# Restricting the GLA intra-chunk attention scores and their causal mask to the two diagonal chunk blocks of each 128-token tile

A Trainium2 kernel in raw Bass, reviewed for correctness before it was run.

## The reference

~~~python
import jax, jax.numpy as jnp
from jax import lax
import numpy as np
D_MODEL = 1024
BATCH = 1
SEQ = 2048
DEPTH = 1
CHUNK = 64
EPS = 1e-6
GLA_HEADS = 4
GLA_DK = 64
GLA_DV = 128
GLA_LOWRANK = 16
GLA_GATE_NORM = 16.0
GLA_QK = GLA_HEADS * GLA_DK
GLA_V = GLA_HEADS * GLA_DV
SWA_HEADS = 8
SWA_KV_HEADS = 2
SWA_HD = 64
SWA_WINDOW = 128
SWA_WIN_CHUNKS = max(1, SWA_WINDOW // CHUNK)
SWA_Q = SWA_HEADS * SWA_HD
SWA_KV = SWA_KV_HEADS * SWA_HD
MIX_WIDTH = GLA_V + SWA_Q
IN_SPLITS = (GLA_QK, GLA_QK, GLA_V, GLA_V, GLA_LOWRANK, SWA_Q, SWA_KV, SWA_KV)
IN_WIDTH = 2 * GLA_QK + 2 * GLA_V + GLA_LOWRANK + SWA_Q + 2 * SWA_KV
N_GROUPS = 4
EXP_PER_GROUP = 8
N_EXPERTS = N_GROUPS * EXP_PER_GROUP
TOP_K = 2
D_FF_EXPERT = 512
MOE_BLOCK = 256
kernel_name = "hymba_gla_swa_sink_hmoe_block"
def rms_norm(x, w):
    xf = x.astype(jnp.float32)
    y = xf * lax.rsqrt(jnp.mean(xf * xf, axis=-1, keepdims=True) + EPS)
    return (y * w.astype(jnp.float32)).astype(x.dtype)
def gla_chunked(q, k, v, log_a):
    B, S, H, dk = q.shape
    nC = S // CHUNK
    f32 = jnp.float32
    def to_chunks(t):
        return t.reshape(B, nC, CHUNK, H, t.shape[-1]).transpose(0, 3, 1, 2, 4).astype(f32)
    qc = to_chunks(q) * (dk ** -0.5)
    kc = to_chunks(k)
    vc = to_chunks(v)
    b = jnp.cumsum(to_chunks(log_a), axis=3)
    b_last = b[:, :, :, -1:]
    q_dec = qc * jnp.exp(b)
    k_inv = kc * jnp.exp(-b)
    k_end = kc * jnp.exp(b_last - b)
    causal = jnp.tril(jnp.ones((CHUNK, CHUNK), dtype=bool))
    att = jnp.einsum('bhnik,bhnjk->bhnij', q_dec, k_inv)
    att = jnp.where(causal, att, 0.0)
    o_intra = jnp.einsum('bhnij,bhnjv->bhniv', att, vc)
    d_state = jnp.einsum('bhnjk,bhnjv->bhnkv', k_end, vc)
    decay = jnp.exp(b_last[:, :, :, 0])
    def step(state, inp):
        dec, ds = inp
        return dec[..., None] * state + ds, state
    s0 = jnp.zeros((B, H, dk, vc.shape[-1]), f32)
    _, s_in = lax.scan(step, s0, (jnp.moveaxis(decay, 2, 0), jnp.moveaxis(d_state, 2, 0)))
    s_in = jnp.moveaxis(s_in, 0, 2)
    o_inter = jnp.einsum('bhnik,bhnkv->bhniv', q_dec, s_in)
    o = o_intra + o_inter
    return o.transpose(0, 2, 3, 1, 4).reshape(B, S, H, vc.shape[-1])
def swa_sink_alibi(q, k, v, sinks):
    B, S, Hq, d = q.shape
    Hkv = k.shape[2]
    R = Hq // Hkv
    nC = S // CHUNK
    W = SWA_WIN_CHUNKS
    qc = q.reshape(B, nC, CHUNK, Hkv, R, d)
    def band(t):
        tc = t.reshape(B, nC, CHUNK, Hkv, d)
        tp = jnp.pad(tc, ((0, 0), (W - 1, 0), (0, 0), (0, 0), (0, 0)))
        return jnp.concatenate([tp[:, w:w + nC] for w in range(W)], axis=2)
    kb = band(k)
    vb = band(v)
    s = jnp.einsum('bnigrd,bnjgd->bngrij', qc, kb, preferred_element_type=jnp.float32) * (d ** -0.5)
    i = jnp.arange(CHUNK)[:, None]
    j = jnp.arange(W * CHUNK)[None, :]
    dist = jnp.abs(i + (W - 1) * CHUNK - j).astype(jnp.float32)
    slopes = (2.0 ** (-8.0 * (jnp.arange(Hq, dtype=jnp.float32) + 1.0) / Hq)).reshape(Hkv, R)
    s = s - slopes[:, :, None, None] * dist
    valid = (jnp.arange(nC)[:, None] - (W - 1) + j // CHUNK) >= 0
    s = jnp.where(valid[None, :, None, None, None, :], s, -jnp.inf)
    sink = jnp.broadcast_to(sinks.astype(jnp.float32).reshape(1, 1, Hkv, R, 1, 1), s.shape[:-1] + (1,))
    p = jax.nn.softmax(jnp.concatenate([s, sink], axis=-1), axis=-1)[..., :-1]
    o = jnp.einsum('bngrij,bnjgd->bnigrd', p.astype(v.dtype), vb)
    return o.reshape(B, S, Hq * d)
def token_mixer(u, w_in, b_in, gla_w_a2, gla_b_a2, gla_norm_w, swa_sinks, w_out):
    B, S, _ = u.shape
    z = u @ w_in + b_in
    points = [int(p) for p in np.cumsum(IN_SPLITS)[:-1]]
    q_a, k_a, v_a, g_a, lr_a, q_b, k_b, v_b = jnp.split(z, points, axis=-1)
    log_a = jax.nn.log_sigmoid((lr_a @ gla_w_a2 + gla_b_a2).astype(jnp.float32)) / GLA_GATE_NORM
    o_a = gla_chunked(q_a.reshape(B, S, GLA_HEADS, GLA_DK), k_a.reshape(B, S, GLA_HEADS, GLA_DK),
                      v_a.reshape(B, S, GLA_HEADS, GLA_DV), log_a.reshape(B, S, GLA_HEADS, GLA_DK))
    o_a = o_a * lax.rsqrt(jnp.mean(o_a * o_a, axis=-1, keepdims=True) + EPS) * gla_norm_w.astype(jnp.float32)
    o_a = (o_a * jax.nn.silu(g_a.reshape(B, S, GLA_HEADS, GLA_DV).astype(jnp.float32)))
    o_a = o_a.reshape(B, S, GLA_V).astype(u.dtype)
    o_b = swa_sink_alibi(q_b.reshape(B, S, SWA_HEADS, SWA_HD), k_b.reshape(B, S, SWA_KV_HEADS, SWA_HD),
                         v_b.reshape(B, S, SWA_KV_HEADS, SWA_HD), swa_sinks).astype(u.dtype)
    return jnp.concatenate([o_a, o_b], axis=-1) @ w_out
def hier_moe(u, w_group, b_group, w_router, b_router, w_gate, w_up, w_down):
    B, S, D = u.shape
    T = B * S
    A = T * TOP_K
    hf = u.reshape(T, D)
    gp = jax.nn.softmax((hf @ w_group).astype(jnp.float32) + b_group.astype(jnp.float32), axis=-1)
    g_w, g_idx = lax.top_k(gp, 1)
    el = ((hf @ w_router).astype(jnp.float32) + b_router.astype(jnp.float32)).reshape(T, N_GROUPS, EXP_PER_GROUP)
    el = jnp.take_along_axis(el, g_idx[:, :, None], axis=1)[:, 0]
    e_val, e_idx = lax.top_k(el, TOP_K)
    gate = jax.nn.softmax(e_val, axis=-1) * g_w
    eid = (g_idx * EXP_PER_GROUP + e_idx).reshape(A)
    order = jnp.argsort(eid)
    eid_s = eid[order]
    tok_s = order // TOP_K
    gate_s = gate.reshape(A)[order]
    sizes = jnp.bincount(eid, length=N_EXPERTS)
    start = jnp.cumsum(sizes) - sizes
    psizes = (sizes + MOE_BLOCK - 1) // MOE_BLOCK * MOE_BLOCK
    pend = jnp.cumsum(psizes)
    pstart = pend - psizes
    dest = pstart[eid_s] + jnp.arange(A) - start[eid_s]
    n_blocks = -(-A // MOE_BLOCK) + N_EXPERTS
    x_pad = jnp.zeros((n_blocks * MOE_BLOCK, D), hf.dtype).at[dest].set(hf[tok_s])
    blk_e = jnp.minimum(jnp.searchsorted(pend, jnp.arange(n_blocks) * MOE_BLOCK, side='right'), N_EXPERTS - 1)
    def expert_block(args):
        xb, e = args
        return (jax.nn.silu(xb @ w_gate[e]) * (xb @ w_up[e])) @ w_down[e]
    y_pad = lax.map(expert_block, (x_pad.reshape(n_blocks, MOE_BLOCK, D), blk_e)).reshape(-1, D)
    y = y_pad[dest] * gate_s[:, None].astype(y_pad.dtype)
    out = jnp.zeros((T, D), y.dtype).at[tok_s].add(y)
    return out.reshape(B, S, D)
def setup_inputs(seed: int = 0) -> dict:
    key = jax.random.key(seed)
    ks = jax.random.split(key, 20)
    f32 = jnp.float32
    L, D = DEPTH, D_MODEL
    nrm = lambda k, shape, s: jax.random.normal(k, shape, f32) * s
    return {
        "x": jax.random.normal(ks[0], (BATCH, SEQ, D), f32),
        "norm1_w": 1.0 + nrm(ks[1], (L, D), 0.02),
        "w_in": nrm(ks[2], (L, D, IN_WIDTH), D ** -0.5),
        "b_in": nrm(ks[3], (L, IN_WIDTH), 0.01),
        "gla_w_a2": nrm(ks[4], (L, GLA_LOWRANK, GLA_QK), GLA_LOWRANK ** -0.5),
        "gla_b_a2": nrm(ks[5], (L, GLA_QK), 0.1),
        "gla_norm_w": 1.0 + nrm(ks[6], (L, GLA_DV), 0.02),
        "swa_sinks": nrm(ks[7], (L, SWA_HEADS), 0.5),
        "w_out": nrm(ks[8], (L, MIX_WIDTH, D), MIX_WIDTH ** -0.5),
        "norm2_w": 1.0 + nrm(ks[9], (L, D), 0.02),
        "w_group": nrm(ks[10], (L, D, N_GROUPS), D ** -0.5),
        "b_group": nrm(ks[11], (L, N_GROUPS), 0.01),
        "w_router": nrm(ks[12], (L, D, N_EXPERTS), D ** -0.5),
        "b_router": nrm(ks[13], (L, N_EXPERTS), 0.01),
        "w_gate": nrm(ks[14], (L, N_EXPERTS, D, D_FF_EXPERT), D ** -0.5),
        "w_up": nrm(ks[15], (L, N_EXPERTS, D, D_FF_EXPERT), D ** -0.5),
        "w_down": nrm(ks[16], (L, N_EXPERTS, D_FF_EXPERT, D), D_FF_EXPERT ** -0.5),
        "final_norm_w": 1.0 + nrm(ks[17], (D,), 0.02),
    }
def reference(x, norm1_w, w_in, b_in, gla_w_a2, gla_b_a2, gla_norm_w, swa_sinks, w_out, norm2_w,
              w_group, b_group, w_router, b_router, w_gate, w_up, w_down, final_norm_w):
    h = x
    for l in range(DEPTH):
        h = h + token_mixer(rms_norm(h, norm1_w[l]), w_in[l], b_in[l], gla_w_a2[l], gla_b_a2[l],
                            gla_norm_w[l], swa_sinks[l], w_out[l])
        h = h + hier_moe(rms_norm(h, norm2_w[l]), w_group[l], b_group[l], w_router[l], b_router[l],
                         w_gate[l], w_up[l], w_down[l])
    return rms_norm(h, final_norm_w)
_drawn_inputs = setup_inputs
def setup_inputs(seed=0):
    import zlib
    import numpy as np
    out = dict(_drawn_inputs(seed))
    spreads = {}
    factors = {'b_in': 2.802,
     'gla_norm_w': 3.571,
     'swa_sinks': 27.568,
     'b_group': 18.276,
     'b_router': 4.728,
     'final_norm_w': 8.285,
     'norm2_w': 3.578}
    for name, (base, spread) in spreads.items():
        noise = np.random.default_rng([zlib.crc32(name.encode()), seed]).standard_normal(out[name].shape)
        drawn = base * np.exp(spread * noise) if base else spread * noise
        out[name] = __import__('jax').numpy.asarray(drawn.astype(out[name].dtype))
    for name, factor in factors.items():
        out[name] = (out[name] * factor).astype(out[name].dtype)
    return out
~~~

## The kernel before

This version passed the check below.

Parts that the change does not touch are left out, as marked.

~~~python
from contextlib import ExitStack
import concourse.bass as bass
import numpy as np
from concourse import mybir
F32 = mybir.dt.float32
BF16 = mybir.dt.bfloat16
I32 = mybir.dt.int32
ALU = mybir.AluOpType
ACT = mybir.ActivationFunctionType
AX = mybir.AxisListType
P = 128
SEQ, D = 2048, 1024
NT = SEQ // P
KD = D // P
CHUNK = 64
EPS = 1e-6
HA, DK, DV, LOWRANK = 4, 64, 128, 16
HB, HD = 8, 64
WK = P + CHUNK
QKA, VA = HA * DK, HA * DV
NEG = -1.0e30
C_QK, C_V, C_G, C_LR, C_QB = 0, 2 * QKA, 2 * QKA + VA, 2 * QKA + 2 * VA, 2 * QKA + 2 * VA + LOWRANK
C_KB = C_QB + HB * HD
C_VB = C_KB + 2 * HD
IN_W = C_VB + 2 * HD
S_QB, S_KB, S_VB, S_LR = C_LR, C_LR + HB * HD, C_LR + HB * HD + 2 * HD, IN_W - LOWRANK
NG, EPG = 4, 8
NE = NG * EPG
NR = NG + NE
FF = 512
KF = FF // P
CAP = 256
MAIN = 160
NOV = 25
NSLOT = (NE + NOV) * CAP
TAIL = 32
SPARE = 2 * P
WIDTHS = (P, P + TAIL // 2, MAIN)
def wait(eng, sem, n):
    if not (isinstance(n, int) and n <= 0):
        eng.wait_ge(sem, n)
def wait_apart(eng, rider, *waits):
    waits = [(sem, n if isinstance(n, int) else eng.compute_val(n)) for sem, n in waits
             if not (isinstance(n, int) and n <= 0)]
    eng.wait_ge(*rider)
    for sem, n in waits:
        eng.wait_ge(sem, n)
CREDIT = 16
class Semaphores:
    def __init__(self, nc, ctx):
        self.made, self.nc, self.ctx = {}, nc, ctx
    def __call__(self, name):
        if name not in self.made:
            self.made[name] = self.ctx.enter_context(self.nc.semaphore(name))
        return self.made[name]
JOBS = [
    ("qk", 0, {"qk_ready": (1, 1)}), ("qdki", 1, {"qdkiT_ready": (1, 1)}),
    ("u2Ta", 2, {"u2T_ready": (2, 1)}), ("u2Tb", 2, {"u2T_ready": (2, 2)}),
    ("att0", 1, {"att_ready": (2, 1)}), ("att1", 1, {"att_ready": (2, 2)}),
    ("dS0", 1, {"Smid_ready": (1, 1)}),
    ("dS1", 1, {"S_ready": (1, 1)}), ("router", 2, {"logits_ready": (1, 1)}),
    ("v", 0, {"v_ready": (1, 1)}),
    ("pTp", 1, {"pT_ready": (3, 1)}), ("pTc0", 1, {"pT_ready": (3, 2)}),
    ("pTc1", 1, {"pT_ready": (3, 3)}), ("g", 0, {"g_ready": (1, 1)}),
    ("og0", 1, {"og_taken": (2, 1)}), ("og1", 1, {"og_taken": (2, 2)}),
    ("ob0", 1, {"ob_taken": (2, 1)}), ("ob1", 1, {"ob_taken": (2, 2)}),
    ("kv", 0, {"kblr_taken": (1, 1), "vb_ready": (1, 1)}), ("mixAT", 1, {"mixAT_taken": (1, 1)}),
    ("la", 0, {"ls_ready": (1, 1)}), ("qb", 0, {"qbT_ready": (1, 1)}),
    ("xTa", -1, {"uT_ready": (2, 2)}), ("xTb", -1, {"uT_ready": (2, 2)}),
    ("wo0", 1, {"h_ready": (2, 1)}), ("wo1", 1, {"h_ready": (2, 2)}),
    ("s0", 0, {"s_taken": (4, 1)}), ("s1", 0, {"s_taken": (4, 2)}),
    ("s2", 0, {"s_taken": (4, 3)}), ("s3", 0, {"s_taken": (4, 4)}),
    ("bb", 0, {"decays_ready": (1, 1)}), ("bl", 0, {"dec_ready": (1, 1)}),
]
INDEX = {name: k for k, (name, _, _) in enumerate(JOBS)}
def mixer(nc, sem, bank, A, C, scratch, ctx):
    def sb(name, shape, dt=F32):
        return ctx.enter_context(nc.sbuf_tensor(name, shape, dt))
    w_in = sb("w_in_sb", [P, KD, IN_W])
    w_out = sb("w_out_sb", [P, KD, D])
    b_tm = sb("b_tm", [P, C_LR + 2 * HD + LOWRANK])
    b_fm = sb("b_fm", [P, 5])
    norm1 = sb("norm1_sb", [P, KD])
    gnorm = sb("gnorm_sb", [P, DV])
    w_a2 = sb("w_a2_sb", [LOWRANK + 1, QKA])
    sinks = sb("sinks_sb", [P, HB])
    w_r = sb("w_r_sb", [P, KD, NR])
    b_r = sb("b_r_sb", [P, NR])
    alibi = sb("alibi", [P, HB, WK])
    cums = sb("cums", [P, 2, P])
    cind = sb("cind", [P, 2])
    causal = sb("causal", [P, P], I32)
    neghalf = sb("neghalf", [P, HA])
    x = sb("x_sb", [P, D])
    h = sb("h_sb", [P, 2, D])
    xT = sb("xT_in", [P, KD, P])
    ones = sb("ones_row", [P, P])
    diag = sb("rstd_diag", [P, P])
    v2 = sb("v2_sb", [P, D])
    junk = sb("junk", [P, D], BF16)
    uT = sb("uT", [P, KD, P])
    u2T = sb("u2T", [P, KD, P])
    ss = sb("ss", [P, 16])
    qk = sb("qk_sb", [P, 2 * QKA])
    v = sb("v_sb", [P, 2, VA])
    g = sb("g_sb", [P, VA])
    gm = sb("gm", [P, VA])
    lrT = sb("lrT", [LOWRANK + 1, P])
    ls = la_t = sb("la_t", [P, QKA])
    g_t = sb("g_t", [P, VA])
    E = sb("decays", [P, 3, QKA])
    dec = sb("dec", [P, 4])
    qd = sb("qd", [P, QKA])
    ki = sb("ki", [P, QKA])
    ke = sb("ke", [P, QKA])
    qdkiT = sb("qdkiT", [P, 4, P])
    attm = sb("attm", [P, HA, P])
    S = sb("S", [P, 2, 2, DV])
    Smid = sb("Smid", [P, 2, DV])
    mixA = sb("mixA", [P, VA])
    mixT = sb("mixT", [P, KD, P])
    qbT = sb("qbT", [P, 4, P])
    kb = sb("kb_sb", [P, 2, WK])
    vb = sb("vb_sb", [P, 2, 2 * HD + LOWRANK])
    vlo = sb("vlo", [CHUNK, 2 * HD])
    sc = sb("sc", [P, HB, WK])
    pp = g_t[:, :].rearrange("p (h j) -> p h j", h=HB)
# ... lines 128 to 134 left out
    def loads(sp):
# ... lines 136 to 154 left out
        for dst, src in [(sinks[:, :], A["swa_sinks"].to_broadcast([P, HB])),
                         (gnorm[:, :], A["gla_norm_w"].to_broadcast([P, DV])),
                         (cums[:, :, :], A["c_cums"]), (cind[:, :], A["c_cind"]),
                         (causal[:, :], A["c_causal"]),
                         (alibi[:, :, :], A["c_alibi"])]:
            sp.dma_start(dst, src).then_inc(sem("late_consts"), 16)
# ... lines 161 to 178 left out
    FIRST, CONSTS, LATE, W_OUT = 5 * 16, 5 * 16, 6 * 16, 7 * 16
# ... lines 180 to 182 left out
    def sp_iter(sp, i, par):
        if not isinstance(i, int) or 1 <= i < NT - 1:
            wait_apart(sp, rider, (sem("ss1_ready"), i + 1))
            nxt = i + 1 if isinstance(i, int) else (i + 1) & (NT - 1)
            sp.dma_start(x[:, :], tile_rows(A["x"], nxt)).then_inc(sem("x_loaded"), 16)
            wait_apart(sp, rider, (sem("uT_ready"), 2 * i + 2))
            src = A["x_t"][nxt] if isinstance(nxt, int) else A["x_t"][bass.ds(nxt, 1)].rearrange("o p k q -> p (o k) q")
            sp.dma_start(xT[:, :, :], src).then_inc(sem("xT_loaded"), 16)
        if not isinstance(i, int) or i < NT:
            if isinstance(i, int) and i == 1:
                clear_spare(sp)
            wait_apart(sp, rider, (sem("h_stored"), 16 * (i - 1)),
                       (sem("v2_ready"), i - 1))
            sp.dma_start(h[:, par, :], tile_rows(A["x"], i)).then_inc(sem("xr_loaded"), 16)
        if not isinstance(i, int) or 1 <= i <= NT:
            wait_apart(sp, rider, (sem("h_ready"), 2 * i))
            sp.dma_start(tile_rows(scratch["h"], i - 1), h[:, 1 - par, :]).then_inc(sem("h_stored"), 16)
            wait_apart(sp, rider, (sem("v2_ready"), i))
            sp.dma_start(tile_rows(scratch["v2"], i - 1), v2[:, :]).then_inc(sem("v2_stored"), 16)
    def runs(k, i):
        lag = JOBS[k][1]
        return not isinstance(i, int) or 0 <= i - lag < NT + (lag < 0)
    def bank_free(k, i):
        j, it = k, i
        for _ in range(12):
# ... lines 208 to 210 left out
            if isinstance(it, int) and it < -1:
                return []
            if runs(j, it):
                name, lag, taken = JOBS[j]
                return [(sem(s), (it - lag) * per + nth) for s, (per, nth) in taken.items()]
        return []
    def pe_iter(pe, i, par):
        bk = {name: bank[k % 8] for k, (name, _, _) in enumerate(JOBS)}
        def on(name):
            k = INDEX[name]
            if not runs(k, i):
                return False
            for s, n in bank_free(k, i):
                wait(pe, s, n)
            return True
        def transposes(name, src, n):
            for c in range(n):
                m = pe.transpose(bk[name][:, c * P:(c + 1) * P], src(c), ident)
            m.then_inc(sem(name + "_done"), 1)
        def project(name, lo, hi, col=0, stop_inc=True):
            for k in range(KD):
                m = pe.matmul(bk[name][:, col:col + hi - lo], uT[:, k, :], w_in[:, k, lo:hi],
                              start=k == 0, stop=k == KD - 1)
            return m
        def project_T(name, lo, hi, col):
            for k in range(KD):
                m = pe.matmul(bk[name][0:hi - lo, col:col + P], w_in[:, k, lo:hi], uT[:, k, :],
                              start=k == 0, stop=k == KD - 1)
            return m
        def transpose_x(t):
            wait(pe, sem("diag_ready"), t + 1)
            pe.matmul(bk["xTa"][:, 0:P], ones[:, :], diag[:, :], start=True, stop=True).then_inc(sem("xTa_done"), 1)
        def wo(n, chunks):
            if chunks[0] == HA:
                if not on(f"wo{n}"):
                    return
                if isinstance(i, int) and i == 1 and n == 0:
                    wait(pe, sem("w_out_loaded"), W_OUT)
                wait(pe, sem("ob_taken"), 2 * i)
            elif not runs(INDEX["wo0"], i):
                return
            for k in chunks:
                if k == 0:
                    wait(pe, sem("mixAT_taken"), i)
                m = pe.matmul(bk[f"wo{n}"][:, :], mixT[:, k, :], w_out[:, k, n * 512:(n + 1) * 512],
                              start=k == HA, stop=k == HA - 1)
            if k == HA - 1:
                m.then_inc(sem("wo_done"), 1)
        if isinstance(i, int) and i == 0:
            transpose_x(0)
        if on("qk"):
            if isinstance(i, int) and i == 0:
                wait(pe, sem(f"w_in_loaded{C_QK}"), 16)
            wait(pe, sem("uT_ready"), 2 * i + 2)
            project("qk", C_QK, C_V).then_inc(sem("qk_done"), 1)
        if on("qdki"):
            wait(pe, sem("qdki_ready"), i)
            for c in range(2):
                pe.transpose(bk["qdki"][:, c * P:(c + 1) * P], qd[:, c * P:(c + 1) * P], ident)
            for c in range(2):
                m = pe.transpose(bk["qdki"][:, (2 + c) * P:(3 + c) * P], ki[:, c * P:(c + 1) * P], ident)
            m.then_inc(sem("qdki_done"), 1)
        if on("u2Ta"):
            wait(pe, sem("v2_ready"), i - 1)
            transposes("u2Ta", lambda c: v2[:, c * P:(c + 1) * P], 4)
        if on("u2Tb"):
            transposes("u2Tb", lambda c: v2[:, (4 + c) * P:(5 + c) * P], 4)
        if on("att0") and on("att1"):
            wait(pe, sem("qdkiT_ready"), i)
            for pr in range(2):
                for a in range(2):
                    r = slice(64 * a, 64 * a + 64)
                    m = pe.matmul(bk[f"att{a}"][:, pr * P:(pr + 1) * P], qdkiT[r, 2 + pr, :], qdkiT[r, pr, :],
                                  start=True, stop=True)
                    if pr == 1:
                        m.then_inc(sem("att_done"), 1)
        if runs(INDEX["dS0"], i):
            wait_apart(pe, rider, *bank_free(INDEX["dS0"], i), *bank_free(INDEX["dS1"], i), (sem("ke_ready"), i))
            for hh in range(HA):
                a, pr = hh % 2, hh // 2
                for c in range(2):
                    r = slice(64 * c, 64 * c + 64)
                    m = pe.matmul(bk[f"dS{c}"][64 * a:64 * a + 64, pr * DV:(pr + 1) * DV],
                                  ke[r, hh * DK:(hh + 1) * DK], v[r, 1 - par, hh * DV:(hh + 1) * DV],
                                  start=True, stop=True)
                    if hh == HA - 1:
                        m.then_inc(sem("dS_done"), 1)
        if on("v"):
            if isinstance(i, int) and i == 0:
                wait(pe, sem(f"w_in_loaded{C_V}"), 16)
            project("v", C_V, C_G).then_inc(sem("v_done"), 1)
        if on("router"):
            if isinstance(i, int):
                wait(pe, sem("w_out_loaded"), W_OUT)
            wait(pe, sem("u2T_ready"), 2 * (i - 2) + 2)
            for k in range(KD):
                m = pe.matmul(bk["router"][:, 0:NR], u2T[:, k, :], w_r[:, k, :], start=k == 0, stop=k == KD - 1)
            m.then_inc(sem("router_done"), 1)
        if on("pTp"):
            wait(pe, sem("p_ready"), 2 * i)
            transposes("pTp", lambda c: pp[:, 2 * c:2 * c + 2, :].rearrange("p h j -> p (h j)"), 4)
        for n in range(2):
            if on(f"pTc{n}"):
                transposes(f"pTc{n}", lambda c: sc[:, 4 * n + c, CHUNK:], 4)
        if on("g"):
            if isinstance(i, int) and i == 0:
                wait(pe, sem(f"w_in_loaded{C_G}"), 16)
            project("g", C_G, C_LR).then_inc(sem("g_done"), 1)
        if on("og0") and on("og1"):
            wait(pe, sem("att_ready"), 2 * (i - 1) + 2)
            wait(pe, sem("Smid_ready"), i)
            for hh in range(HA):
                pr, a = hh // 2, hh % 2
                pe.matmul(bk[f"og{a}"][:, pr * DV:(pr + 1) * DV], attm[:, hh, :], v[:, 1 - par, hh * DV:(hh + 1) * DV],
                          start=pr == 0, stop=False, skip_group_check=True)
            for pr in range(2):
                o = slice(pr * DV, (pr + 1) * DV)
                for a in range(2):
                    r = slice(64 * a, 64 * a + 64)
                    pe.matmul(bk[f"og{a}"][0:64, o], qdkiT[r, pr, 0:64], S[r, 1 - par, pr, :],
                              start=False, stop=True, skip_group_check=True)
                    m = pe.matmul(bk[f"og{a}"][64:128, o], qdkiT[r, pr, 64:128], Smid[r, pr, :],
                                  start=False, stop=True, skip_group_check=True)
                    if pr == 1:
                        m.then_inc(sem("og_done"), 1)
        if on("ob0") and on("ob1"):
            wait(pe, sem("pT_ready"), 3 * i)
            wait(pe, sem("vlo_ready"), i - 1)
            first_tile = isinstance(i, int) and i == 1
            for a in range(2):
                for gg in range(2):
                    m = pe.matmul(bk[f"ob{a}"][gg * HD:(gg + 1) * HD, 0:2 * P], vb[:, 1 - par, gg * HD:(gg + 1) * HD],
                                  pTc[:, 4 * gg + a:4 * gg + 4:2, :], start=True, stop=first_tile, skip_group_check=True)
                if first_tile:
                    m.then_inc(sem("ob_done"), 1)
            if not first_tile:
                for a in range(2):
                    r = slice(64 * a, 64 * a + 64)
                    for gg in range(2):
                        vp = vlo[:, gg * HD:(gg + 1) * HD] if a == 0 else vb[64:128, par, gg * HD:(gg + 1) * HD]
                        m = pe.matmul(bk[f"ob{a}"][gg * HD:(gg + 1) * HD, 0:2 * P], vp, pTp[r, 2 * gg:2 * gg + 2, :],
                                      start=False, stop=True, skip_group_check=True)
                    m.then_inc(sem("ob_done"), 1)
        if on("kv"):
# ... lines 355 to 365 left out
        if on("qb"):
            if isinstance(i, int) and i == 0:
                wait(pe, sem("w_qb_loaded"), 16)
            for m_ in range(4):
                m = project_T("qb", S_QB + m_ * P, S_QB + (m_ + 1) * P, m_ * P)
                if m_ == 0:
                    on("la")
                    wait(pe, sem("vb_ready"), i + 1)
                    pe.transpose(bk["la"][0:LOWRANK, QKA:QKA + P], vb[:, par, 2 * HD:], ident).then_inc(sem("lrT_done"), 1)
                if m_ == 2:
                    wait(pe, sem("lrT_ready"), i + 1)
                    pe.matmul(bk["la"][:, 0:QKA], lrT[:, :], w_a2[:, :], start=True, stop=True).then_inc(sem("la_done"), 1)
            m.then_inc(sem("qb_done"), 1)
        if (not isinstance(i, int) or i + 1 < NT) and on("xTa"):
# ... lines 380 to 405 left out
    BK = {name: bank[k % 8] for k, (name, _, _) in enumerate(JOBS)}
    def act_iter(act, i, par):
# ... lines 408 to 415 left out
        if old:
            wait(act, sem("qdki_done"), i)
            wait(act, sem("og_done"), 2 * (i - 1))
            act.activation(qdkiT[:, :, :].rearrange("p a b -> p (a b)"), BK["qdki"][:, :], ACT.Copy)\
                .then_inc(sem("qdkiT_ready"), 1)
            for n, (name, dst) in enumerate((("pTp", pTp[:, :, :]), ("pTc0", pTc[:, 0:4, :]), ("pTc1", pTc[:, 4:8, :]))):
                wait(act, sem(name + "_done"), i)
                wait(act, sem("ob_done"), 2 * (i - 1))
                act.activation(dst.rearrange("p a b -> p (a b)"), BK[name][:, :], ACT.Copy).then_inc(sem("pT_ready"), 1)
        if not isinstance(i, int) or i + 1 < NT:
            wait(act, sem("rstd1_ready"), i + 1)
# ... lines 427 to 456 left out
        if new:
            wait(act, sem("lrT_done"), i + 1)
            wait(act, sem("la_done"), i)
            act.activation(lrT[0:LOWRANK, :], BK["la"][0:LOWRANK, QKA:QKA + P], ACT.Copy).then_inc(sem("lrT_ready"), 1)
            wait(act, sem("la_done"), i + 1)
            wait(act, sem("bl_done"), i)
            act.activation(la_t[:, :], BK["la"][:, 0:QKA], ACT.Abs).then_inc(sem("la_abs"), 1)
            act.wait_ge(sem("la_abs"), 2 * i + 1)
            act.activation(la_t[:, :], la_t[:, :], ACT.Exp, scale=-1.0).then_inc(sem("la_abs"), 1)
# ... lines 466 to 482 left out
        if new:
# ... lines 484 to 487 left out
            act.activation(E[:, 0:2, :].rearrange("p a b -> p (a b)"), BK["bb"][:, :], ACT.Exp)
            act.activation(E[:, 2, :], BK["bb"][:, 0:QKA], ACT.Exp, scale=-1.0).then_inc(sem("decays_ready"), 1)
            wait(act, sem("bl_done"), i + 1)
            wait(act, sem("S_ready"), i)
            act.activation(dec[:, :], BK["bl"][:, 0:4], ACT.Exp).then_inc(sem("dec_ready"), 1)
            wait(act, sem("nm_ready"), i + 1)
            for hh in range(HB):
                act.activation(sc[:, hh, :], sc[:, hh, :], ACT.Exp, bias=nm[:, hh:hh + 1], accum_out=sums[:, hh:hh + 1])
            act.activation(esink, esink, ACT.Exp).then_inc(sem("exps_ready"), 1)
    def dve_iter(v_, i, par):
# ... lines 498 to 506 left out
        def spread_x(t):
# ... lines 508 to 510 left out
            for k in range(KD):
                m = dve.scalar_tensor_tensor(uT[:, k, :], xT[:, k, :], norm1[:, k:k + 1], BK["xTa"][:, 0:P], ALU.mult, ALU.mult)
                if k % 4 == 3:
                    m.then_inc(sem("uT_ready"), 1)
        if isinstance(i, int) and i == 0:
            dve.memset(ones[:, :], 1.0)
            dve.memset(nought[:, :], 0.0).then_inc(sem("filled"), 1)
            dve.memset(lrT[:, :], 1.0).then_inc(sem("filled"), 1)
            dve.memset(attm[:, :, :], 0.0).then_inc(sem("filled"), 1)
            dve.memset(S[:, 0, :, :], 0.0).then_inc(sem("filled"), 1)
            dve.memset(kb[:, :, 0:CHUNK], 0.0).then_inc(sem("filled"), 1)
            wait(v_, sem("first_consts"), FIRST)
            normalise_x(0)
            spread_x(0)
        if old:
# ... lines 526 to 528 left out
            dve.scalar_tensor_tensor(qd[:, :], qk[:, 0:QKA], DK ** -0.5, E[:, 0, :], ALU.mult, ALU.mult)
            dve.tensor_tensor(ki[:, :], qk[:, QKA:], E[:, 2, :], ALU.mult).then_inc(sem("qdki_ready"), 1)
            dve.tensor_tensor(ke[:, :], qk[:, QKA:], E[:, 1, :], ALU.mult).then_inc(sem("ke_ready"), 1)
            wait(v_, sem("exps_ready"), i)
            dve.tensor_tensor(den, sums, esink, ALU.add).then_inc(sem("den_steps"), 1)
            v_.wait_ge(sem("den_steps"), 2 * (i - 1) + 1)
            dve.reciprocal(rden, den).then_inc(sem("den_steps"), 1)
            v_.wait_ge(sem("den_steps"), 2 * (i - 1) + 2)
            wait(v_, sem("gm_ready"), i)
            for dst, lo, hi in ((pp[:, :, :], 0, CHUNK), (sc[:, :, CHUNK:], CHUNK, WK)):
                dve.tensor_tensor(dst, sc[:, :, lo:hi], rden.unsqueeze(2).to_broadcast([P, HB, hi - lo]), ALU.mult)\
                    .then_inc(sem("p_ready"), 1)
        if new:
            if isinstance(i, int) and i == 0:
                wait(v_, sem("b_qk_loaded"), 16)
            if not isinstance(i, int) or i >= 1:
                wait(v_, sem("s_done"), 4 * i)
                dve.tensor_copy(kb[:, :, 0:CHUNK], kb[:, :, P:WK])
            wait(v_, sem("qk_done"), i + 1)
            dve.tensor_tensor(qk[:, :], BK["qk"][:, :], b_tm[:, C_QK:C_V], ALU.add).then_inc(sem("qk_ready"), 1)
        if old2:
            for n, name in enumerate(("u2Ta", "u2Tb")):
                wait(v_, sem(name + "_done"), i - 1)
                wait(v_, sem("router_done"), i - 2)
                dve.tensor_tensor(u2T[:, 4 * n:4 * n + 4, :], BK[name][:, :].rearrange("p (a b) -> p a b", a=4),
                                  norm2[:, 4 * n:4 * n + 4].unsqueeze(2).to_broadcast([P, 4, P]), ALU.mult)\
                    .then_inc(sem("u2T_ready"), 1)
        if old:
            for a in range(2):
                if isinstance(i, int) and i == 1:
                    wait(v_, sem("filled"), 5)
                wait_apart(v_, rider, (sem("og_done"), 2 * (i - 1)),
                           (sem("att_done"), 2 * (i - 1) + a + 1))
                dve.copy_predicated(attm[:, a::2, :], causal[:, None, :].to_broadcast([P, 2, P]),
                                    BK[f"att{a}"][:, 0:2 * P].rearrange("p (a b) -> p a b", a=2))\
                    .then_inc(sem("att_ready"), 1)
        if old:
            wait(v_, sem("dS_done"), 2 * (i - 1) + 2)
            wait(v_, sem("dec_ready"), i)
            for pr in range(2):
                m = dve.scalar_tensor_tensor(Smid[:, pr, :], S[:, 1 - par, pr, :], dec[:, 2 * pr:2 * pr + 1],
                                             BK["dS0"][:, pr * DV:(pr + 1) * DV], ALU.mult, ALU.add)
            m.then_inc(sem("Smid_ready"), 1)
            v_.wait_ge(sem("Smid_ready"), i)
            for pr in range(2):
                m = dve.scalar_tensor_tensor(S[:, par, pr, :], Smid[:, pr, :], dec[:, 2 * pr + 1:2 * pr + 2],
                                             BK["dS1"][:, pr * DV:(pr + 1) * DV], ALU.mult, ALU.add)
            m.then_inc(sem("S_ready"), 1)
        if new:
            wait(v_, sem("v_done"), i + 1)
            if isinstance(i, int) and i == 0:
                wait(v_, sem("consts"), CONSTS)
            dve.tensor_tensor(v[:, par, :], BK["v"][:, :], b_tm[:, C_V:C_G], ALU.add).then_inc(sem("v_ready"), 1)
            if not isinstance(i, int) or i + 1 < NT:
                normalise_x(i + 1)
        if old2:
            wait(v_, sem("router_done"), i - 1)
            t = i - 2
            dst = logits[:, t, :] if isinstance(t, int) else logits[:, bass.ds(t, 1), :].rearrange("p o n -> p (o n)")
            dve.tensor_tensor(dst, BK["router"][:, 0:NR], b_r[:, :], ALU.add).then_inc(sem("logits_ready"), 1)
        if new:
            wait(v_, sem("g_done"), i + 1)
            wait(v_, sem("gm_ready"), i)
            dve.tensor_tensor(g[:, :], BK["g"][:, :], b_tm[:, C_G:C_LR], ALU.add).then_inc(sem("g_ready"), 1)
        if old:
            wait(v_, sem("rstdg_ready"), i)
            wait(v_, sem("mixAT_done"), i - 1)
            wait(v_, sem("gm_ready"), i)
            for a in range(2):
                dve.tensor_tensor(mixA[:, :].rearrange("p (a c b) -> p a c b", a=2, c=2)[:, :, a, :],
                                  BK[f"og{a}"][:, 0:2 * DV].rearrange("p (a b) -> p a b", a=2),
                                  ss[:, 12 + a:16:2].unsqueeze(2).to_broadcast([P, 2, DV]), ALU.mult)\
                    .then_inc(sem("og_taken"), 1)
            v_.wait_ge(sem("og_taken"), 2 * i)
            dve.tensor_tensor(mixA[:, :], mixA[:, :], gm[:, :], ALU.mult).then_inc(sem("mixA_ready"), 1)
        if new:
            wait(v_, sem("kblr_taken"), i + 1)
            wait(v_, sem("ob_done"), 2 * i)
            dve.tensor_tensor(vb[:, par, :], BK["kv"][:, P:2 * P + LOWRANK], b_tm_vb, ALU.add).then_inc(sem("vb_ready"), 1)
            if not isinstance(i, int) or i >= 1:
                dve.tensor_copy(vlo[:, :], vb[64:128, 1 - par, 0:2 * HD]).then_inc(sem("vlo_ready"), 1)
            wait(v_, sem("kb_halves"), i + 1)
            dve.tensor_copy(kb[64:128, 0, CHUNK:], kb[0:64, 0, CHUNK:])
            dve.tensor_copy(kb[0:64, 1, CHUNK:], kb[64:128, 1, CHUNK:]).then_inc(sem("kb_ready"), 1)
            wait(v_, sem("la_ln"), i + 1)
            dve.scalar_tensor_tensor(ls[:, :], BK["la"][:, 0:QKA], 0.0, la_t[:, :], ALU.min, ALU.subtract)\
                .then_inc(sem("ls_ready"), 1)
            if not isinstance(i, int) or i + 1 < NT:
                spread_x(i + 1)
        if old:
            wait(v_, sem("xr_loaded"), 16 * i)
            for n in range(2):
                wait(v_, sem("wo_done"), 2 * (i - 1) + n + 1)
                hs = h[:, 1 - par, n * 512:(n + 1) * 512]
                dve.tensor_tensor(hs, BK[f"wo{n}"][:, :], hs, ALU.add).then_inc(sem("h_ready"), 1)
        if new:
            wait(v_, sem("g_ln"), i + 1)
# ... lines 626 to 629 left out
            for n in range(4):
                wait(v_, sem("s_done"), 4 * i + n + 1)
                heads = slice(4 * (n // 2) + n % 2, 4 * (n // 2) + 4, 2)
                dve.scalar_tensor_tensor(sc[:, heads, :], BK[f"s{n}"][:, 0:2 * WK].rearrange("p (a b) -> p a b", a=2),
                                         HD ** -0.5, alibi[:, heads, :], ALU.mult, ALU.add).then_inc(sem("s_taken"), 1)
            v_.wait_ge(sem("s_taken"), 4 * i + 4)
            if isinstance(i, int) and i == 0:
                dve.memset(sc[:, :, 0:CHUNK], NEG).then_inc(sem("filled"), 1)
                v_.wait_ge(sem("filled"), 6)
            dve.tensor_reduce(m_, sc[:, :, :], AX.X, ALU.max).then_inc(sem("max_steps"), 1)
# ... lines 640 to 649 left out
    def pool_iter(po, i, par):
# ... lines 651 to 653 left out
        def rstd(ready, done, step, n_ready, n_done, src, dst, width, count, *also):
            wait_apart(po, rider, (sem(ready), n_ready), *also)
            pool.tensor_scalar(src, src, 1.0 / count, EPS, ALU.mult, ALU.add).then_inc(sem(step), 1)
            wait(po, sem(step), n_done)
# ... lines 658 to 667 left out
                 (sem("mixA_ready"), i - 1))
            rstd("ss2_ready", "rstd2_ready", "mean2", i, i, ss[:, 8:9], ss[:, 9:10], 1, D,
                 (sem("v2_ready"), i - 1))
        if new:
            if isinstance(i, int) and i == 0:
                wait(po, sem("late_consts"), LATE)
            wait(po, sem("mixA_ready"), i)
            wait(po, sem("sig_ready"), i + 1)
            pool.tensor_tensor(gm[:, :], g[:, :], g_t[:, :], ALU.mult).then_inc(sem("gm_step"), 1)
            po.wait_ge(sem("gm_step"), i + 1)
            pool.tensor_tensor(gm[:, :].rearrange("p (a b) -> p a b", a=HA), gm[:, :].rearrange("p (a b) -> p a b", a=HA),
                               gnorm[:, None, :].to_broadcast([P, HA, DV]), ALU.mult).then_inc(sem("gm_ready"), 1)
    return loads, act_loads, sp_iter, pe_iter, act_iter, dve_iter, pool_iter
def pipeline(eng, step):
    step(eng, 0, 0)
    step(eng, 1, 1)
    with eng.Fori(1, NT // 2) as pair:
        step(eng, 2 * pair, 0)
        step(eng, 2 * pair + 1, 1)
    step(eng, NT, 0)
    step(eng, NT + 1, 1)
def host_constants():
    i, j = np.arange(P)[None, :], np.arange(P)[:, None]
    same = (i // CHUNK) == (j // CHUNK)
    q, k = np.arange(P)[:, None], np.arange(P + CHUNK)[None, :]
    kpos = k - CHUNK
    back = q // CHUNK - np.floor_divide(kpos, CHUNK)
    slopes = 2.0 ** (-8.0 * (np.arange(HB) + 1.0) / HB)
    alibi = np.where((back >= 0) & (back <= 1), -slopes[:, None, None] * np.abs(q - kpos)[None], NEG)
    return {
        "c_ident": np.eye(P, dtype=np.float32),
        "c_cums": np.stack([((j <= i) & same) / 16.0, ((j > i) & same) / 16.0], 1).astype(np.float32),
        "c_cind": (np.arange(P)[:, None] // CHUNK == np.arange(2)[None, :]).astype(np.float32) / 16.0,
        "c_causal": ((j <= i) & same).astype(np.int32),
        "c_alibi": np.ascontiguousarray(alibi.transpose(1, 0, 2)).astype(np.float32),
        "c_neghalf": np.full((P, HA), -0.5, np.float32),
        "c_rank": (j < i).astype(np.float32) - 1.0,
        "c_tie": np.tile(np.arange(EPG, 0, -1, dtype=np.float32), (P, 1)),
        "c_cols": np.tile(np.arange(NE, dtype=np.float32) * CAP, (P, 1)),
        "c_ovj": np.arange(NOV, dtype=np.float32)[None, :],
        "c_tok": (1 + np.arange(NT)[None, :] * P + np.arange(P)[:, None]).astype(np.float32),
        "c_rep": np.concatenate([np.tile(np.eye(P, TAIL, dtype=np.float32), (1, P // TAIL)),
                                 np.arange(P, dtype=np.float32)[:, None] // TAIL,
                                 (SEQ + 1 + np.arange(2) * P + np.arange(P)[:, None])], 1).astype(np.float32),
        "c_iota": np.tile(np.arange(P, dtype=np.float32), (P, 1)),
    }
def routing(nc, sem, bank, A, K, scratch, ctx):
    def sb(name, shape, dt=F32):
        return ctx.enter_context(nc.sbuf_tensor(name, shape, dt))
    rank_c = sb("rank_c", [P, P])
    ones = sb("ones", [P, P])
    cols = sb("cols", [P, NE])
    ovj = sb("ovj", [1, NOV])
    tok = sb("tok", [P, NT])
    iota = sb("iota", [P, P])
    rep = sb("rep", [P, P + 3])
    NCOL = NSLOT // P
    column_t = sb("column_t", [P, 2 * NT, NCOL])
    idx_f = sb("idx_f", [P, NE])
    empty = sb("empty", [P, NCOL])
    put_f = sb("put_f", [P, NCOL])
    spread = sb("spread", [P, 2, NE])
    place = sb("place", [P, 2 * NT, P])
    column = sb("column", [P, 2 * NT, NCOL])
    lof, hif = sb("slot_lo_f", [P, 2 * NT]), sb("slot_hi_f", [P, 2 * NT])
    gmax, wsum, gw = sb("gmax", [P, NT]), sb("wsum", [P, NT]), sb("gw", [P, NT])
    eg, ohg, pg = sb("eg", [P, NT, NG]), sb("ohg", [P, NT, NG]), sb("pg", [P, NT, NG])
# ... lines 735 to 738 left out
    OH = sb("OH", [P, 2, NT, NE])
    OHs, OHcum = sb("OHs", [P, NE, NT]), sb("OHcum", [P, NE, NT])
    later = sb("later", [P, NE, NT])
    tot, cnt, nov, cumov, base = (sb(n, [P, NE]) for n in ("tot", "cnt", "nov", "cumov", "base"))
    novi = sb("novi", [P, NE], I32)
    one_row = sb("one_row", [P, NE])
    slot = sb("slot", [P, 2, NT])
    lo, hi = (sb(n, [P, 2, NT], I32) for n in ("slot_lo", "slot_hi"))
    ovc, meta_f = sb("ovc", [1, NOV, NE]), sb("meta_f", [1, NE + NOV + 1])
    logits, gates, dest, idx, meta = K["logits"], K["gates"], K["dest"], K["idx"], K["meta"]
# ... lines 749 to 763 left out
    def pe_part(pe):
        pe.wait_ge(sem("onehots_ready"), 1)
        pe.wait_ge(sem("route_consts"), 6 * 16)
        pe.matmul(bank[0][:, :], rank_c[:, :], flat(OHs), start=True, stop=False)
        pe.matmul(bank[0][:, :], ones[:, :], flat(OHcum), start=False, stop=True)
        pe.matmul(bank[1][:, 0:NE], ones[:, :], tot[:, :], start=True, stop=True).then_inc(sem("ranks_done"), 1)
        for g in range(2 * NT):
            if g % PART == 0:
# ... lines 772 to 774 left out
        pe.wait_ge(sem("spread_args"), 1)
        pe.matmul(bank[3][:, 0:NE], rep[:, 0:P], idx_f[:, :], start=True, stop=True).then_inc(sem("slot_sums"), 1)
        for g in range(2 * NT):
            if g % PART == 0:
# ... lines 779 to 784 left out
    PART = 8
# ... lines 786 to 911 left out
def experts(nc, sem, bank, A, K, scratch, W, ctx):
    def sb(name, shape, dt=F32):
        return ctx.enter_context(nc.sbuf_tensor(name, shape, dt))
# ... lines 915 to 924 left out
    G, U, XB, YB = bank[0:2], bank[2:4], bank[4:6], bank[6:8]
# ... lines 926 to 1112 left out
def finish(nc, sem, A, scratch, W, ctx):
    def sb(name, shape, dt=F32):
        return ctx.enter_context(nc.sbuf_tensor(name, shape, dt))
    PIECES = ((0, 1), (1, 4), (4, 12), (12, 16))
# ... lines 1117 to 1154 left out
def program(nc, A):
    with ExitStack() as ctx:
        sem = Semaphores(nc, ctx)
        bank = [ctx.enter_context(nc.psum_tensor(f"bank{n}", [P, 512], F32)) for n in range(8)]
        def sb(name, shape, dt=F32):
            return ctx.enter_context(nc.sbuf_tensor(name, shape, dt))
# ... lines 1161 to 1165 left out
        K = {"put": put, "weight": weight, "ident": ident[:, :], "norm2": norm2[:, :], "logits": logits, "tie": tie, "gates": gates, "dest": dest[:, :],
             "idx": idx[:, :], "meta": meta}
        scratch = {"h": nc.dram_tensor("h_dram", (SEQ + SPARE, D), F32).ap(), "v2": nc.dram_tensor("v2_dram", (SEQ, D), F32).ap()}
        with ExitStack() as mem:
            mix_sp_loads, mix_act_loads, mix_sp, mix_pe, mix_act, mix_dve, mix_pool = mixer(nc, sem, bank, A, K, scratch, mem)
        wts = ctx.enter_context(nc.sbuf_tensor("wts", [P, 3 * KD * FF], F32))
# ... lines 1172 to 1307 left out
def kernel(**inputs):
# ... lines 1309 to 1320 left out
    A = {k: nc.dram_tensor(k + "_in", v.shape, mybir.dt.from_np(v.dtype), kind="ExternalInput").ap() for k, v in a.items()}
    A["out"] = nc.dram_tensor("out", (SEQ, D), F32, kind="ExternalOutput").ap()
# ... lines 1323 to 1326 left out
~~~

## The change

A tile of 128 tokens holds two chunks of 64, and the gated linear attention needs scores only inside a chunk. The change computes just those two 64 by 64 diagonal blocks per head, each block on its own half of the PSUM partitions, where the earlier code computed the full 128 by 128 product. The mask shrinks to one 64-column triangle per partition half, and two predicated copies per head parity place the blocks in `attm`, whose off-diagonal blocks stay at their initial zeros. The PE waits before the score matmuls are gathered in `wait_apart`, as the state update below them already does.

~~~diff
--- before.py
+++ after.py
@@ -88,9 +88,9 @@
     b_r = sb("b_r_sb", [P, NR])
     alibi = sb("alibi", [P, HB, WK])
     cums = sb("cums", [P, 2, P])
     cind = sb("cind", [P, 2])
-    causal = sb("causal", [P, P], I32)
+    causal = sb("causal", [P, CHUNK], I32)
     neghalf = sb("neghalf", [P, HA])
     x = sb("x_sb", [P, D])
     h = sb("h_sb", [P, 2, D])
     xT = sb("xT_in", [P, KD, P])
@@ -274,15 +274,17 @@
             wait(pe, sem("v2_ready"), i - 1)
             transposes("u2Ta", lambda c: v2[:, c * P:(c + 1) * P], 4)
         if on("u2Tb"):
             transposes("u2Tb", lambda c: v2[:, (4 + c) * P:(5 + c) * P], 4)
-        if on("att0") and on("att1"):
-            wait(pe, sem("qdkiT_ready"), i)
+        if runs(INDEX["att0"], i):
+            wait_apart(pe, rider, *bank_free(INDEX["att0"], i), *bank_free(INDEX["att1"], i), (sem("qdkiT_ready"), i))
             for pr in range(2):
                 for a in range(2):
                     r = slice(64 * a, 64 * a + 64)
-                    m = pe.matmul(bk[f"att{a}"][:, pr * P:(pr + 1) * P], qdkiT[r, 2 + pr, :], qdkiT[r, pr, :],
-                                  start=True, stop=True)
+                    for c in range(2):
+                        t = slice(CHUNK * c, CHUNK * c + CHUNK)
+                        m = pe.matmul(bk[f"att{a}"][t, pr * CHUNK:(pr + 1) * CHUNK], qdkiT[r, 2 + pr, t], qdkiT[r, pr, t],
+                                      start=True, stop=True)
                     if pr == 1:
                         m.then_inc(sem("att_done"), 1)
         if runs(INDEX["dS0"], i):
             wait_apart(pe, rider, *bank_free(INDEX["dS0"], i), *bank_free(INDEX["dS1"], i), (sem("ke_ready"), i))
@@ -558,11 +560,12 @@
                 if isinstance(i, int) and i == 1:
                     wait(v_, sem("filled"), 5)
                 wait_apart(v_, rider, (sem("og_done"), 2 * (i - 1)),
                            (sem("att_done"), 2 * (i - 1) + a + 1))
-                dve.copy_predicated(attm[:, a::2, :], causal[:, None, :].to_broadcast([P, 2, P]),
-                                    BK[f"att{a}"][:, 0:2 * P].rearrange("p (a b) -> p a b", a=2))\
-                    .then_inc(sem("att_ready"), 1)
+                for t in (slice(0, CHUNK), slice(CHUNK, P)):
+                    m = dve.copy_predicated(attm[t, a::2, t], causal[t, None, :].to_broadcast([CHUNK, 2, CHUNK]),
+                                            BK[f"att{a}"][t, 0:2 * CHUNK].rearrange("p (a b) -> p a b", a=2))
+                m.then_inc(sem("att_ready"), 1)
         if old:
             wait(v_, sem("dS_done"), 2 * (i - 1) + 2)
             wait(v_, sem("dec_ready"), i)
             for pr in range(2):
@@ -697,9 +700,9 @@
     return {
         "c_ident": np.eye(P, dtype=np.float32),
         "c_cums": np.stack([((j <= i) & same) / 16.0, ((j > i) & same) / 16.0], 1).astype(np.float32),
         "c_cind": (np.arange(P)[:, None] // CHUNK == np.arange(2)[None, :]).astype(np.float32) / 16.0,
-        "c_causal": ((j <= i) & same).astype(np.int32),
+        "c_causal": (np.arange(P)[:, None] % CHUNK <= np.arange(CHUNK)[None, :]).astype(np.int32),
         "c_alibi": np.ascontiguousarray(alibi.transpose(1, 0, 2)).astype(np.float32),
         "c_neghalf": np.full((P, HA), -0.5, np.float32),
         "c_rank": (j < i).astype(np.float32) - 1.0,
         "c_tie": np.tile(np.arange(EPG, 0, -1, dtype=np.float32), (P, 1)),
~~~

## The check

The check is the build for the chip, then a run in the instruction-level simulator with its race detector on. The run must end, and the outputs must be finite and agree with the reference within bounds. The ways it can end:

A. it passes
B. a data race: two accesses to the same memory (SBUF, PSUM or DRAM) that nothing orders, a PSUM bank conflict among them
C. a semaphore race: a wait that different increments can meet, or an increment or clear that is not ordered with a wait and can change what the wait sees
D. deadlock or hang: instructions wait on each other for ever, whether the build finds the cycle, the simulator stops, or the run times out
E. NaN or inf turns up in an output or on the way
F. wrong values: finite, but they differ from the reference by more than the check allows
G. a read of memory that was never written or still holds another tile's data, or an access out of bounds
H. the build refuses the kernel: no space, an operand or instruction that the hardware rules do not allow, or a check of the builder such as low-precision accumulation
I. the chip stops the program with an error

## The review, before the run

**Score matmuls.** Each matmul takes `qdkiT[r, 2 + pr, t]` as stationary (64 rows, 64 columns) and `qdkiT[r, pr, t]` as moving. It writes `bk[f"att{a}"][t, pr * CHUNK:(pr + 1) * CHUNK]`. The output is [key, query] for head 2·pr + a, chunk c, which is the diagonal block of the old product. Operands start at partition 64a and the output at 64c. The unchanged `dS` matmuls already use all four such combinations in the same dtype.

**Row and column tiles in PSUM.** The Trainium skill's PSUM page says that two row tiles must not write one bank and quadrant together. Here the row tile follows `a`, and so does the bank, so the two row tiles never share a bank. The two values of `c` share a bank but write partitions 0–63 and 64–127.

**Accumulation flags.** Every matmul has `start=True, stop=True`. The `pr == 1` start clears written bits over its bank and quadrants but leaves the data of columns 0–63. Nothing accumulates there later. The old score code and `dS` rely on the same behaviour.

**Columns read.** The matmuls fill columns 0–127 on all partitions. The copies read `[t, 0:2 * CHUNK]`, exactly that range.

**Counts of `att_done`.** The increment is outside the `c` loop and under `pr == 1`, so there is one per `a` and two per trip. It sits on the last matmul into that bank, and matmuls complete in program order. The DVE waits for `2 * (i - 1) + a + 1`: 1 and 2 at i=1, 31 and 32 at i=16.

**Counts of `att_ready`.** `m.then_inc` follows the loop over `t`, so it is still one per `a` and two per trip. `og` waits for `2 * (i - 1) + 2`. The next users of the banks are `pTc1` (job 12, bank 4) and `g` (job 13, bank 5), waiting for the first and second increment. The first copy has no increment of its own, but the second follows it on the same queue. `Smid` already uses one increment for two instructions in this way.

**PE waits.** `on(...)` applied `runs` and `bank_free`; the new code applies both. Jobs 4 and 5 follow jobs 28 and 29 of the previous trip, giving `s_taken` at least 4(i−1)+3 and 4(i−1)+4, plus `qdkiT_ready` at least i. These are the old conditions. `wait_apart` computes three values at once, as the `dS` call does. The same `rider` is waited on at `dS`, immediately after this section, in every trip where `att` runs.

**`attm`.** The off-diagonal blocks are zeroed by `dve.memset(attm[:, :, :], 0.0)`, guarded by `filled` 5 at i=1, and nothing writes them afterwards. `og` therefore still reads a complete 128 by 128 operand. Reuse is held by `og_done` at `2 * (i - 1)`. The two copies write disjoint partitions. Inside the blocks, masked entries keep their zeros on every trip, as before.

**Mask.** `np.arange(P)[:, None] % CHUNK <= np.arange(CHUNK)[None, :]` has shape [128, 64] and means local key ≤ local query. That is the old `(j <= i) & same` on the diagonal blocks. The SBUF tile is also [P, CHUNK], so the DMA shapes agree. `same` still serves `c_cums`.

**Copy operands.** Destination, mask and data are all [64, 2, 64] and start on the same partition. Heads `a::2` match the `pr` order in the bank. Only one data input is in PSUM and only the mask is in SBUF. The mask remains int32.

**Numerics.** Each kept score is the same 64-term product. Omitting cross-chunk products removes only values that were never copied.

**Least trust.** `causal` loses 256 bytes per partition, so later mixer tensors shift, and regions that later phases reuse overlap different mixer bytes. `w_in` takes 74,240 bytes and precedes `causal`, while `wts` needs 49,152, so if it reuses that start its overlap is unchanged. The later expert buffers are not fully shown. A second small doubt is register use on PE, with three more computed values per loop half.

Chances: A 91%, B 3%, C 1%, D 1%, E 0.5%, F 1%, G 0.5%, H 1.5%, I 0.5%.

Forecast: A.

## The result

The version passed the check. It also gave the right result on a Trainium2 chip.

## An earlier try

An earlier version of this change failed with a data race:

~~~text
PsumBankConflict: PSUM bank conflict (core 0): PE WRITE(bank4) and the earlier PE WRITE(bank4) both use PSUM bank 4, partitions 0-31, and nothing orders them: the earlier instruction is PE instruction #101 and engine PE is only synchronized with PE instructions through #100. PSUM collision: two Tensor Engine matmuls from different row tiles (stationary operands at SBUF partitions 0 and 64, tiling mode 64x64) write the same PSUM bank quadrant (partitions 0-63 and 0-63) without ordering. The PE array runs different row tiles of one tiling mode concurrently; on trn2 this is NRT error 1004 (PSUM_COLLISION) at 4 or more fp32 columns per matmul and silently wrong sums at 1-2 columns. Order the two with a semaphore wait, or put them on different banks. (neuron-cc's scheduler fences such pairs, in a pass concourse does not run; Tile serializes the accesses to each PSUM bank.)
Prior Instruction I-489 :  PE Matmult wait:S[qdkiT_ready]>=1 out=[dt.float32@bank4_set:[[512, 64], [1, 64]]] in=[dt.float32@qdkiT_set:[[512, 64], [1, 64]], dt.float32@qdkiT_set+256:[[512, 64], [1, 64]]] start_tensor_calc=True stop_tensor_calc=True tile_size=(64, 64) tile_position=(0, 0) 
[cut]
~~~

From that version to this one:

~~~diff
--- before.py
+++ after.py
@@ -269,29 +269,29 @@
                 pe.transpose(bk["qdki"][:, c * P:(c + 1) * P], qd[:, c * P:(c + 1) * P], ident)
             for c in range(2):
                 m = pe.transpose(bk["qdki"][:, (2 + c) * P:(3 + c) * P], ki[:, c * P:(c + 1) * P], ident)
             m.then_inc(sem("qdki_done"), 1)
         if on("u2Ta"):
             wait(pe, sem("v2_ready"), i - 1)
             transposes("u2Ta", lambda c: v2[:, c * P:(c + 1) * P], 4)
         if on("u2Tb"):
             transposes("u2Tb", lambda c: v2[:, (4 + c) * P:(5 + c) * P], 4)
-        if on("att0") and on("att1"):
-            wait(pe, sem("qdkiT_ready"), i)
+        if runs(INDEX["att0"], i):
+            wait_apart(pe, rider, *bank_free(INDEX["att0"], i), *bank_free(INDEX["att1"], i), (sem("qdkiT_ready"), i))
             for pr in range(2):
                 for a in range(2):
-                    r, hh = slice(64 * a, 64 * a + 64), 2 * pr + a
+                    r = slice(64 * a, 64 * a + 64)
                     for c in range(2):
                         t = slice(CHUNK * c, CHUNK * c + CHUNK)
-                        m = pe.matmul(bk[f"att{c}"][t, hh * CHUNK:(hh + 1) * CHUNK], qdkiT[r, 2 + pr, t], qdkiT[r, pr, t],
+                        m = pe.matmul(bk[f"att{a}"][t, pr * CHUNK:(pr + 1) * CHUNK], qdkiT[r, 2 + pr, t], qdkiT[r, pr, t],
                                       start=True, stop=True)
-                        if hh == HA - 1:
-                            m.then_inc(sem("att_done"), 1)
+                    if pr == 1:
+                        m.then_inc(sem("att_done"), 1)
         if runs(INDEX["dS0"], i):
             wait_apart(pe, rider, *bank_free(INDEX["dS0"], i), *bank_free(INDEX["dS1"], i), (sem("ke_ready"), i))
             for hh in range(HA):
                 a, pr = hh % 2, hh // 2
                 for c in range(2):
                     r = slice(64 * c, 64 * c + 64)
                     m = pe.matmul(bk[f"dS{c}"][64 * a:64 * a + 64, pr * DV:(pr + 1) * DV],
                                   ke[r, hh * DK:(hh + 1) * DK], v[r, 1 - par, hh * DV:(hh + 1) * DV],
                                   start=True, stop=True)
@@ -555,22 +555,22 @@
                 dve.tensor_tensor(u2T[:, 4 * n:4 * n + 4, :], BK[name][:, :].rearrange("p (a b) -> p a b", a=4),
                                   norm2[:, 4 * n:4 * n + 4].unsqueeze(2).to_broadcast([P, 4, P]), ALU.mult)\
                     .then_inc(sem("u2T_ready"), 1)
         if old:
             for a in range(2):
                 if isinstance(i, int) and i == 1:
                     wait(v_, sem("filled"), 5)
                 wait_apart(v_, rider, (sem("og_done"), 2 * (i - 1)),
                            (sem("att_done"), 2 * (i - 1) + a + 1))
-                t = slice(CHUNK * a, CHUNK * a + CHUNK)
-                dve.copy_predicated(attm[t, :, t], causal[t, None, :].to_broadcast([CHUNK, HA, CHUNK]),
-                                    BK[f"att{a}"][t, 0:HA * CHUNK].rearrange("p (a b) -> p a b", a=HA))\
-                    .then_inc(sem("att_ready"), 1)
+                for t in (slice(0, CHUNK), slice(CHUNK, P)):
+                    m = dve.copy_predicated(attm[t, a::2, t], causal[t, None, :].to_broadcast([CHUNK, 2, CHUNK]),
+                                            BK[f"att{a}"][t, 0:2 * CHUNK].rearrange("p (a b) -> p a b", a=2))
+                m.then_inc(sem("att_ready"), 1)
         if old:
             wait(v_, sem("dS_done"), 2 * (i - 1) + 2)
             wait(v_, sem("dec_ready"), i)
             for pr in range(2):
                 m = dve.scalar_tensor_tensor(Smid[:, pr, :], S[:, 1 - par, pr, :], dec[:, 2 * pr:2 * pr + 1],
                                              BK["dS0"][:, pr * DV:(pr + 1) * DV], ALU.mult, ALU.add)
             m.then_inc(sem("Smid_ready"), 1)
             v_.wait_ge(sem("Smid_ready"), i)
             for pr in range(2):
~~~

## Which parts matter

Each of these was run through the same check:

- the change without its part at lines 278 to 279 (from `if on("att0") and on("att1"):`) of the kernel before: passed the check
- the change without its part at lines 283 to 284 (from `m = pe.matmul(bk[f"att{a}"][:, pr * P:(pr + 1) * P], qdkiT[r, 2 + pr, `) of the kernel before: gave wrong values ("output 0 (1, 2048, 1024): relative error 1.283e+00 (under 2e-2 is asked for); farthest at (0, 983, 162): 26.39185333251953 for -36.775394439697266")
- the change without its part at lines 562 to 564 (from `dve.copy_predicated(attm[:, a::2, :], causal[:, None, :].to_broadcast(`) of the kernel before: was refused by the build ("AssertionError: Failed to broadcast [[64, 128], [1, 1], [1, 64]] to [128, 2, 128] /   line 1258, in program: @block.vector /   line 1261, in _: pipeline(v_, mix_dve)")

## Why

**Row tiles and banks.** This was the riskiest place, and an earlier try decides it. Each score matmul contracts over 64 partitions, `r = slice(64 * a, 64 * a + 64)`, so `a` picks the row tile of the PE array. The earlier try wrote `bk[f"att{c}"][t, hh * CHUNK:(hh + 1) * CHUNK]`, with the bank chosen by chunk. For `c = 0` both row tiles then wrote bank 4, partitions 0-63.

The tool named exactly that: stationary operands at SBUF partitions 0 and 64, the same bank quadrant, nothing ordering them. The prior instruction waits for `qdkiT_ready` at 1, which is `i`, so it belongs to trip 1. Its output at offset 0 and operands at offsets 0 and 256 make it the matmul for `pr = 0`, `a = 0`, `c = 0`. Disjoint columns did not help. The Trainium skill's PSUM page likewise puts the danger at bank and quadrant, not at address.

The passing version writes `bk[f"att{a}"][t, pr * CHUNK:(pr + 1) * CHUNK]`. Bank and row tile now follow the same index, so each of the two banks gets one row tile from the score matmuls. The two chunks in one bank land on partitions 0-63 and 64-127. The neighbouring `dS` matmuls keep the same rule with the roles swapped: both `r` and the bank follow `c`.

**Layout between PE and DVE.** The PE fills columns 0-127 of each bank: two heads of 64 columns, with the chunk given by the partition half. The copies read `BK[f"att{a}"][t, 0:2 * CHUNK]` as two blocks of 64.

With the old matmul kept, the run gave a relative error of 1.283. The old layout puts head `pr` at column `pr * P`, so columns 64-127 hold the first head's scores against the second chunk's queries. The new copy would take them for the second head. With the old copy kept, the build refused to broadcast the 64-column mask to `[128, 2, 128]`. The matmul, the copy and the narrower mask therefore move together.

**Counts.** `att_done` rises once per `a`, under `pr == 1` and outside the `c` loop: two per trip. The waits are `2 * (i - 1) + a + 1`, so 1 and 2 on trip 1 and 31 and 32 on trip 16. Matmuls complete in program order, so the last one in a bank stands for the earlier ones. Under the same `pr == 1` test, an increment inside the `c` loop would give four per trip and release the DVE early (not run).

**One increment for two copies.** `m.then_inc(sem("att_ready"), 1)` sits on the second copy. The VectorE page's model says that an instruction whose SBUF input starts in another quadrant than the last such input waits for all earlier Vector instructions to finish. The second mask starts at partition 64, the first at 0, so under that model the second copy's completion covers the first.

**Off-diagonal blocks.** `og` still reads the whole of `attm[:, hh, :]`. The zeros come from `dve.memset(attm[:, :, :], 0.0)`, and no copy writes those blocks afterwards. Dropping that memset was not run.

**Waits on PE.** The regrouped `wait_apart` carries the old conditions: both `bank_free` lists and `qdkiT_ready` at `i`. The version without this part also passed, so it is neither what removes the bank conflict nor needed for the check.

**Not settled.** The earlier try stopped at its first error, so whether it had others is unknown. No run isolates the shared increment or the shifted SBUF addresses. No timing is shown.

## On a chip

The version also gave the right result on a Trainium2 chip; speed and repeated runs remain open, since nothing is shown for them. The danger that the earlier try met is a chip matter too: the tool message and the Trainium skill's PSUM page give error 1004 at 4 or more fp32 columns per matmul, and these matmuls have 64.

## The review in hindsight

The forecast was right. The deciding step was "Here the row tile follows `a`, and so does the bank, so the two row tiles never share a bank." That is exactly the property the earlier try lacked, and the review checked it before counting semaphores.

Its line "These are the old conditions" about the PE waits agrees with the run in which that part was left out and which passed. Matching the filled columns against `[t, 0:2 * CHUNK]` covered the slip that the left-out matmul part produced.

One step was thinner than the rest. For the shared `att_ready` increment it said that "the second follows it on the same queue" and pointed to `Smid` as precedent. It named no rule for completion, though the kernel before passed with that shape in `Smid`. The two copies start at partitions 0 and 64, and that change of quadrant gives a further reason under the VectorE page's model of held instructions. The conclusion stands.

## What to carry to other kernels

When a full-width matmul is cut into 64-row or 64-column blocks, list for each block its row tile (the stationary operand's start partition), its bank and its output partitions. Two different row tiles of one tiling mode must not write one bank and quadrant without a wait or an explicit drain, even in different columns; this version keeps its score matmuls apart by letting the bank follow the row index, and other matmuls that use the same banks need the same check. Then check that the columns the PE fills, the columns the reader takes and the mask's shape changed together, because here leaving the matmul in the old form gave wrong values and leaving the copy in the old form gave a refused build.
